# A change to a kernel

A Trainium2 kernel in Tile. Each change is traced through the code before it is run; then its result is given, and at the end why.

## The inputs

From the reference program:

~~~python
D_MODEL = 1024
BATCH = 1
SEQ = 1024
DEPTH = 1
DEC_BATCH = 8
DEC_SEQ = 8
PAST_LEN = 2048
PAGE_SIZE = 128
HEAD_DIM = 64
MIX_WIDTH = D_MODEL
GROUP_WIDTH = MIX_WIDTH // 4
RET_HEADS = GROUP_WIDTH // HEAD_DIM
RET_CHUNK = 128
ATTN_HEADS = GROUP_WIDTH // HEAD_DIM
ATTN_KV_HEADS = ATTN_HEADS // 2
ATTN_GROUP = ATTN_HEADS // ATTN_KV_HEADS
WINDOW = 128
ATTN_BLOCK = WINDOW
CONF_CH = GROUP_WIDTH
CONF_WIDTH = 31
SC_CH = GROUP_WIDTH
SC_WIDTH = 3
D_FF = 4 * D_MODEL
IN_WIDTH = 4 * GROUP_WIDTH + (ATTN_HEADS + 2 * ATTN_KV_HEADS) * HEAD_DIM + 2 * CONF_CH + 3 * SC_CH
EPS = 1e-6
kernel_name = 'hybrid_parallel_headgroup_decoder_step'
_drawn_inputs = setup_inputs
def setup_inputs(seed: int = 0) -> dict:
    key = jax.random.key(seed)
    ks = jax.random.split(key, 24)
    wb = min(WINDOW, PAST_LEN)
    def nrm(k, shape, s):
        return jax.random.normal(k, shape, jnp.float32) * s
    return {
        'x_prompt': nrm(ks[0], (BATCH, SEQ, D_MODEL), 1.0),
        'x_sample': nrm(ks[1], (DEC_BATCH, DEC_SEQ, D_MODEL), 1.0),
        'c_prompt': nrm(ks[2], (BATCH, D_MODEL), 1.0),
        'c_sample': nrm(ks[3], (DEC_BATCH, D_MODEL), 1.0),
        'state_ret': nrm(ks[4], (DEPTH, DEC_BATCH, RET_HEADS, HEAD_DIM, HEAD_DIM), 0.5),
        'cache_swa_k': nrm(ks[5], (DEPTH, DEC_BATCH, wb, ATTN_KV_HEADS, HEAD_DIM), 1.0),
        'cache_swa_v': nrm(ks[6], (DEPTH, DEC_BATCH, wb, ATTN_KV_HEADS, HEAD_DIM), 1.0),
        'state_conf': nrm(ks[7], (DEPTH, DEC_BATCH, CONF_WIDTH - 1, CONF_CH), 0.5),
        'state_sconv': nrm(ks[8], (DEPTH, DEC_BATCH, SC_WIDTH - 1, SC_CH), 1.0),
        'ada_w': nrm(ks[9], (DEPTH, D_MODEL, 6 * D_MODEL), 0.5 * D_MODEL ** -0.5),
        'ada_b': nrm(ks[10], (DEPTH, 6 * D_MODEL), 0.02),
        'norm1_g': 1.0 + nrm(ks[11], (DEPTH, D_MODEL), 0.02),
        'norm2_g': 1.0 + nrm(ks[12], (DEPTH, D_MODEL), 0.02),
        'w_in': nrm(ks[13], (DEPTH, D_MODEL, IN_WIDTH), D_MODEL ** -0.5),
        'q_norm_g': 1.0 + nrm(ks[14], (DEPTH, HEAD_DIM), 0.02),
        'k_norm_g': 1.0 + nrm(ks[15], (DEPTH, HEAD_DIM), 0.02),
        'attn_sinks': nrm(ks[16], (DEPTH, ATTN_HEADS), 0.5),
        'conf_dw': nrm(ks[17], (DEPTH, CONF_WIDTH, CONF_CH), CONF_WIDTH ** -0.5),
        'conf_ln_g': 1.0 + nrm(ks[18], (DEPTH, CONF_CH), 0.02),
        'conf_ln_b': nrm(ks[19], (DEPTH, CONF_CH), 0.02),
        'sconv_dw': nrm(ks[20], (DEPTH, SC_WIDTH, SC_CH), SC_WIDTH ** -0.5),
        'w_out': nrm(ks[21], (DEPTH, MIX_WIDTH, D_MODEL), MIX_WIDTH ** -0.5),
        'w_ff1': nrm(ks[22], (DEPTH, D_MODEL, D_FF), D_MODEL ** -0.5),
        'w_ff2': nrm(ks[23], (DEPTH, D_FF, D_MODEL), D_FF ** -0.5),
    }
def setup_inputs(seed=0):
    import zlib
    import numpy as np
    out = dict(_drawn_inputs(seed))
    spreads = {}
    factors = {'norm2_g': 6.314,
     'q_norm_g': 200.0,
     'k_norm_g': 29.382,
     'attn_sinks': 64.0,
     'conf_ln_g': 30.42,
     'conf_ln_b': 31.283,
     'state_sconv': 3.05}
    for name, (base, spread) in spreads.items():
        noise = np.random.default_rng([zlib.crc32(name.encode()), seed]).standard_normal(out[name].shape)
        drawn = base * np.exp(spread * noise) if base else spread * noise
        out[name] = jnp.asarray(drawn.astype(out[name].dtype))
    for name, factor in factors.items():
        out[name] = (out[name] * factor).astype(out[name].dtype)
    return out
~~~

## The kernel

This version passes the check below. Parts that the changes do not touch are left out, as marked.

~~~python
from contextlib import ExitStack
import numpy as np
import concourse.bass as bass
import concourse.tile as tile
from concourse import mybir
from concourse._compat import with_exitstack
F32 = mybir.dt.float32
F32R = mybir.dt.float32r
AF = mybir.ActivationFunctionType
ALU = mybir.AluOpType
AX = mybir.AxisListType
PSUM = bass.MemoryType.PSUM
P = 128
D = 1024
NT = 1088
SEQ = 1024
NB = 8
# ... lines 18 to 20 left out
CH = [(0, 384), (384, 384), (768, 320)]
PROMPT = [384, 384, 256]
G = 4
NEG = -1.0e30
# ... lines 25 to 31 stand in the diff
             "sb": 2048, "sc": 2304, "sh": 2560}
    cols = []
    for b in IN_BLOCKS:
        if b.startswith("aq"):
            g = int(b[2])
            for kv in range(2):
# ... lines 38 to 43 left out
def mixed_rows():
    rows = list(range(256))
    for g in range(2):
        for kv in range(2):
            s = 256 + (kv * 2 + g) * 64
            rows += range(s, s + 64)
    return np.array(rows + list(range(512, 1024)))
def pack(parts):
    at, where = 0, {}
    for name, a in parts:
        where[name] = (at, a.shape[1])
        at += a.shape[1]
    out = np.zeros((P, at), np.float32)
    for name, a in parts:
        s, n = where[name]
        out[: a.shape[0], s : s + n] = a
    return out, where
def shape_constants():
# ... lines 62 to 69 left out
    rmask = np.stack([np.stack([decay(P, logg[2 * pr + hh]) for pr in range(2)], 1) for hh in range(2)], 1)
    smask = np.zeros((64, 2, 2, 64))
    for hh in range(2):
# ... lines 73 to 75 left out
    def qdec(n, reps):
        out = np.zeros((P, 2, n * reps))
        for hh in range(2):
            for pr in range(2):
                out[hh * 64 : hh * 64 + 64, pr] = np.tile(np.exp((np.arange(n) + 1.0) * logg[2 * pr + hh]), reps)
        return out
    kdec = np.exp((P - 1.0 - np.arange(P))[:, None] * logg[None]) * 0.125
    kdec_s = np.tile(np.exp((7.0 - np.arange(8))[:, None] * logg[None]), (NB, 1)) * 0.125
    cdec = np.zeros((P, 2))
    cdec_s = np.zeros((P, 2))
    for hh in range(2):
# ... lines 87 to 89 left out
    own = np.zeros((64, NB))
# ... lines 91 to 94 left out
    bias = np.stack([np.where(ok, -slope[h] * dist, NEG) for h in range(4)], 1)
    dist = (np.arange(8)[:, None] + P) - np.arange(P + 8)[None, :]
    ok = (dist >= 0) & (dist <= P)
    bias_s = np.stack([np.where(ok, -slope[h] * dist, NEG) for h in range(4)], 0).reshape(32, P + 8)
# ... lines 99 to 131 stand in the diff
    DVE.memset(eps[:, 0:1], EPS)
    DVE.memset(eps[:, 1:2], EPS / 4)
# ... lines 134 to 143 stand in the diff
        return raw, lo_engine
    def weight_split(raw, lo_engine):
        hi = wp.tile([P, 1024], F32R, tag="wh", name=nm("wh"), bufs=2)
        lo = wp.tile([P, 1024], F32R, tag="wl", name=nm("wl"), bufs=2)
        ACT.copy(hi, raw)
        lo_engine.tensor_tensor(out=lo, in0=raw, in1=hi, op=ALU.subtract)
        return hi, lo
    def product(ps, hi, lo, act, ks, w0=lambda n: n * P):
        n = len(ks)
        for x, k in enumerate(ks):
            ah, al = act(k)
            wh, wl = hi[:, w0(x) : w0(x) + P], lo[:, w0(x) : w0(x) + P]
            PE.matmul(ps, wh, ah, start=x == 0, stop=False)
            PE.matmul(ps, wh, al, start=False, stop=False)
            PE.matmul(ps, wl, ah, start=False, stop=x == n - 1)
    def act_tiles():
        return [[[hp.tile([P, 4, CH[c][1]], F32R, tag=f"{p}{c}", name=nm(f"{p}{c}")) for p in ("hi", "lo")]
                 for half in range(2)] for c in range(3)]
    def act_of(tiles, c):
# ... lines 163 to 170 stand in the diff
    def modulated(tiles, c, k, src, r, a, b, t):
        hi, lo = tiles[c][k // 4]
# ... lines 173 to 180 stand in the diff
            POOL.tensor_tensor(out=sv, in0=src[:, w : w + 64], in1=r[:, w : w + 64], op=ALU.mult)
            POOL.tensor_tensor(out=s3, in0=s3, in1=a[:, k, 1:9].unsqueeze(2).to_broadcast([P, NB, NS]), op=ALU.mult)
            POOL.tensor_tensor(out=s3, in0=s3, in1=b[:, k, 1:9].unsqueeze(2).to_broadcast([P, NB, NS]), op=ALU.add)
            ACT.copy(hi[:, w : w + 64], sv)
            POOL.tensor_tensor(out=lo[:, w : w + 64], in0=sv, in1=hi[:, w : w + 64], op=ALU.subtract)
    with ExitStack() as gctx:
# ... lines 187 to 200 stand in the diff
                PE.transpose(pt[:, j * P : (j + 1) * P], flat[:, j * P : (j + 1) * P], ident)
            src = pt.rearrange("p (j g n) -> p g j n", j=4, g=4)[:, :, :, 0:9]
            dst = mod[:, s * 16 : (s + 1) * 16, :].rearrange("p (g j) n -> p g j n", g=4)
            b = ada_b[:, s * 16 : (s + 1) * 16].rearrange("p (g j) -> p g j", g=4)
            DVE.tensor_tensor(out=dst, in0=src, in1=b.unsqueeze(3).to_broadcast([P, 4, 4, 9]), op=ALU.add)
# ... lines 206 to 209 left out
        xT = A["xT"]
# ... lines 211 to 213 left out
        for k in range(8):
            st = []
            for half in range(2):
                c, p = slots[(2 * k + half) % 6]
                t = hp.tile([P, 1024], F32, tag=f"{p}{c}", name=nm("ada0"))
# ... lines 219 to 227 stand in the diff
            ps = mm_psum(w)
            for k in range(8):
                q = tmp(w)
                ACT.activation(q, M[:, k, c0 : c0 + w], AF.Square)
                PE.matmul(ps, ones, q, start=k == 0, stop=k == 7)
            r = r1_all[:, c0 : c0 + w]
            rstd(ps, w, r, tmp(w))
            r1.append(r)
# ... lines 236 to 252 stand in the diff
            for i in idx:
                fetch(i)
                ws.append(weight_split(*loaded[i]))
            for c, (c0, w) in enumerate(CH):
                for n, (hi, lo) in zip(names, ws):
                    ps = mm_psum(w)
                    product(ps, hi, lo, act_of(h, c), range(8))
                    evac(n, c, c0, w, ps)
        background = []
        def pump(n):
            for _ in range(min(n, len(background))):
                background.pop(0)()
        def ada_later(s):
            ps = misc_psum()
            for k in range(8):
                t = gp.tile([P, 2056], F32, tag="ws", name=nm("ada"), bufs=2)
                for half in range(2):
                    nc.sync.dma_start(t[:, half * 1024 : (half + 1) * 1024], A["ada_w"][s, k, half])
                ada_k(ps, lambda g: t[:, g * 512 : (g + 1) * 512], k)
            ada_finish(s, ps)
        glu = [gp.tile([P, 30 + SEQ + NB * 38], F32, tag=f"glu{j}", name=f"glu{j}") for j in range(2)]
# ... lines 274 to 279 left out
            if c == 2:
                f(ap[:, PROMPT[c] : w].rearrange("p (b q) -> p b q", b=NB), 1)
        def evac_c(n, c, c0, w, ps):
# ... lines 283 to 289 stand in the diff
                if c == 2:
                    b3 = lambda t: t[:, pw:w].rearrange("p (b q) -> p b q", b=NB)
                    DVE.tensor_tensor(out=glu_s[j][:, :, 30:38], in0=b3(ps), in1=b3(sg), op=ALU.mult)
        cdw = cmv("cdw").rearrange("p (j t) -> p j t", j=2)
# ... lines 294 to 310 stand in the diff
            t = tmp(w)
            POOL.tensor_tensor(out=t, in0=y[0], in1=y[1], op=ALU.add)
            ps = misc_psum()[:, :w]
            PE.matmul(ps, ones, t, start=True, stop=True)
            for j in range(2):
                DVE.scalar_tensor_tensor(y[j], ps, -4.0, y[j], ALU.mult, ALU.add)
            sq = [tmp(w), tmp(w)]
            for j in range(2):
                ACT.activation(sq[j], y[j], AF.Square)
            POOL.tensor_tensor(out=sq[0], in0=sq[0], in1=sq[1], op=ALU.add)
            ps = misc_psum()[:, :w]
            PE.matmul(ps, ones, sq[0], start=True, stop=True)
            r = tmp(w)
# ... lines 324 to 336 stand in the diff
            q = tmp(w)
            ACT.activation(q, ps, AF.Square)
            pv = misc_psum()[:, :w]
            PE.matmul(pv, bd, q, start=True, stop=True)
            r = tmp(w)
# ... lines 342 to 353 left out
        def values():
# ... lines 355 to 360 left out
            for q in range(2):
                pt = misc_psum()
                for j in range(4):
                    b = 4 * q + j
                    PE.transpose(pt[:8, j * P : (j + 1) * P], vT[:, SEQ + b * 8 : SEQ + b * 8 + 8], ident)
                ACT.copy(vnew[:, 4 * q : 4 * q + 4, :], pt[:8].rearrange("p (a b) -> p a b", a=4))
            nc.sync.dma_start(O["k_p"], kT[:, SEQ - P : SEQ])
            nc.sync.dma_start(O["v_p"], vtok[:, 7, :])
# ... lines 369 to 382 stand in the diff
            nk = 2 * P - lo
            k0 = max(n - 1, 0) * P
            ws = gp.tile([P, 2056], F32, tag="ws", name=nm("ws"), bufs=2)
            small = gp.tile([P, 16], F32, tag="small", name=nm("small"), bufs=2)
            s = ws[:, 0:1028].rearrange("p (h k) -> p h k", h=4)
            pT = ws[:, 1028:2052].rearrange("p (v b g q) -> p v b g q", v=2, b=2, g=2)
            pss = [misc_psum().rearrange("p (g k) -> p g k", g=2) for kv in range(2)]
            for g in range(2):
                for kv in range(2):
                    PE.matmul(pss[kv][:, g, :nk], M[kv * 64 : kv * 64 + 64, MB + g, n * P : (n + 1) * P],
                              kT[kv * 64 : kv * 64 + 64, k0 : k0 + nk], start=True, stop=True)
            POOL.tensor_copy(s[:, :, 256:257], sinks)
            for kv in range(2):
                DVE.scalar_tensor_tensor(s[:, 2 * kv : 2 * kv + 2, lo:256], pss[kv][:, :, :nk], 0.125,
# ... lines 397 to 403 stand in the diff
                for b in kbs:
                    for g in range(2):
                        PE.transpose(pt[:, b, g, :], s[:, 2 * kv + g, b * P : (b + 1) * P], ident)
                ACT.copy(pT[:, kv, kbs[0] :], pt[:, kbs[0] :])
            po = misc_psum()[:, 0:256]
            for b in kbs:
                for kv in range(2):
                    PE.matmul(po[kv * 64 : kv * 64 + 64, :], vtok[:, n - 1 + b, kv * 64 : kv * 64 + 64],
# ... lines 412 to 426 stand in the diff
                ps = misc_psum()[:, 0:136]
                for j in range(4):
# ... lines 429 to 435 stand in the diff
                PE.transpose(pt[:, 0:P], s[:, 0, 0:P], ident)
                PE.transpose(pt[:8, P : 2 * P], s[:, 0, P : P + 8], ident)
                pT = ws[:, 256:512]
                ACT.copy(pT[:, 0:P], pt[:, 0:P])
# ... lines 440 to 468 stand in the diff
            k, v = ret["k"], ret["v"]
            rows = slice(0, w)
            pt = misc_psum()[:w, :].rearrange("p (a j f) -> p a j f", a=2, j=2)
            for j in range(2):
                PE.transpose(pt[:, 0, j, :], k[j][:, t0 : t0 + w], ident)
                PE.transpose(pt[:, 1, j, :], v[j][:, t0 : t0 + w], ident)
            ws = gp.tile([P, 2056], F32, tag="ws", name=nm("ws"), bufs=2)
            kv = ws[:, 0:512].rearrange("p (a f) -> p a f", a=2)
            kd = cmv("kdec_s" if sample else "kdec")[rows]
            DVE.tensor_tensor(out=kv[rows, 0].rearrange("p (h d) -> p h d", h=4),
                              in0=pt[:, 0].rearrange("p j (h d) -> p (j h) d", h=2),
                              in1=kd.unsqueeze(2).to_broadcast([w, 4, 64]), op=ALU.mult)
            ACT.copy(kv[rows, 1], pt[:, 1].rearrange("p j f -> p (j f)"))
# ... lines 482 to 488 stand in the diff
                for hh in range(2):
                    r = slice(hh * 64, hh * 64 + 64)
# ... lines 491 to 497 stand in the diff
            s_in = ret["s_in"] if sample else ret.get("s")
            for j in range(2):
                for hh in range(2):
                    r = slice(hh * 64, hh * 64 + 64)
                    c0 = j * P + hh * 64
# ... lines 503 to 523 left out
                    DVE.scalar_tensor_tensor(s_in[:, :, j, :], s_in[:, :, j, :], cmv("cdec_s")[:, j : j + 1], pS,
                                             ALU.mult, ALU.add)
# ... lines 526 to 538 left out
                        DVE.scalar_tensor_tensor(s[:, j, :], s_in[:, j, :], cmv("cdec")[:, j : j + 1], pS[:, j, :],
                                                 ALU.mult, ALU.add)
# ... lines 541 to 546 left out
        def ret_norm(c):
            c0, w = CH[c]
            for j in range(2):
                o = M[:, MA + j, c0 : c0 + w]
                ps = misc_psum()[:, :w]
                PE.matmul(ps, cen, o, start=True, stop=True)
                sq = tmp(w)
                ACT.activation(sq, ps, AF.Square)
                ACT.copy(o, ps)
                pv = misc_psum()[:, :w]
# ... lines 557 to 568 stand in the diff
                sg[j] = (u, us)
        def evac_s(n, c, c0, w, ps):
            j = int(n[2])
            y = M[:, MD + j, c0 : c0 + w]
            if n.startswith("sc"):
# ... lines 574 to 579 left out
            if c == 2:
                b3 = lambda t: t[:, pw:w].rearrange("p (b q) -> p b q", b=NB)
                DVE.tensor_tensor(out=us[:, :, 2:10], in0=b3(ps), in1=b3(y), op=ALU.mult)
                spans.append((b3(y), lambda t: us[:, :, t : t + 8]))
                nc.sync.dma_start(O["sconv_p"][:, j], u[:, SEQ : SEQ + 2])
                nc.sync.dma_start(O["sconv_s"][:, j], us[:, :, 8:10])
            for dst, src in spans:
# ... lines 587 to 639 stand in the diff
            hi, lo = act_of(mix, c)(k)
            src = M[:, k, c0 : c0 + w]
            ACT.copy(hi, src)
            DVE.tensor_tensor(out=lo, in0=src, in1=hi, op=ALU.subtract)
        def evac_sb(n, c, c0, w, ps):
            j = int(n[2])
            y = M[:, MD + j, c0 : c0 + w]
# ... lines 647 to 653 stand in the diff
        x1 = xp.tile([P, 8, NT], F32, tag="x1", name="x1")
        def add_gated(dst, ps, c, gate, src, t):
            pw = PROMPT[c]
            DVE.scalar_tensor_tensor(dst[:, :pw], ps[:, :pw], gate[:, 0:1], src[:, :pw], ALU.mult, ALU.add)
            if c == 2:
                b3 = lambda a: a[:, pw : pw + 64].rearrange("p (b q) -> p b q", b=NB)
                DVE.tensor_tensor(out=b3(t), in0=b3(ps), in1=gate[:, 1:9].unsqueeze(2).to_broadcast([P, NB, NS]),
                                  op=ALU.mult)
                DVE.tensor_tensor(out=dst[:, pw : pw + 64], in0=t[:, pw : pw + 64], in1=src[:, pw : pw + 64], op=ALU.add)
        with ExitStack() as octx:
            op = octx.enter_context(tc.tile_pool(name="op", bufs=1))
            ssq = [op.tile([P, CH[c][1]], F32, tag=f"ssq{c}", name=f"ssq{c}") for c in range(3)]
# ... lines 666 to 674 stand in the diff
                    for m, (hi, lo) in zip(ms, ws):
# ... lines 676 to 682 stand in the diff
                            ACT.activation(ssq[c], dst, AF.Square)
                        else:
                            q = tmp2(w)
                            ACT.activation(q, dst, AF.Square)
                            POOL.tensor_tensor(out=ssq[c], in0=ssq[c], in1=q, op=ALU.add)
                        done[c] += 1
# ... lines 689 to 695 stand in the diff
                PE.matmul(ps, ones, ssq[c], start=True, stop=True)
                rstd(ps, w, r2[c], tmp2(w))
                for k in range(8):
                    modulated(h2, c, k, x1[:, k, c0 : c0 + w], r2[c], a2, mod[:, 24:32, :], tmp2(w))
        up = fctx.enter_context(tc.tile_pool(name="up", bufs=2))
        NG = FF // P // G
# ... lines 702 to 710 stand in the diff
                    ACT.activation(t, ps, AF.Relu)
                    uh, ul = u[c][0][:, b, :], u[c][1][:, b, :]
                    ACT.activation(uh, t, AF.Square)
                    DVE.tensor_tensor(out=t, in0=t, in1=t, op=ALU.mult)
                    DVE.tensor_tensor(out=ul, in0=t, in1=uh, op=ALU.subtract)
            return u
        def ff2(g, u, last):
            for mp in range(4):
                hi, lo = weight_split(*weight(A["w_ff2"][g, mp], POOL))
                for m2 in range(2):
                    m = 2 * mp + m2
                    for c, (c0, w) in enumerate(CH):
# ... lines 723 to 725 left out
                        dst = x1[:, m, c0 : c0 + w]
# ... lines 727 to 735 left out
def kernel(**inputs):
# ... lines 737 to 739 left out
    c_ = np.ascontiguousarray
    def fm(x, n):
        return c_(x.T.reshape(n, P, x.shape[0]).transpose(1, 0, 2))
    def blocks(w):
        k, n = w.shape
# ... lines 745 to 751 stand in the diff
    ]
    sk = a["attn_sinks"][0]
    mixc += [
        ("cdw", fm(a["conf_dw"][0], 2).reshape(P, -1)), ("sdw", fm(a["sconv_dw"][0], 2).reshape(P, -1)),
        ("cln_g", a["conf_ln_g"][0].reshape(2, P).T), ("cln_b", a["conf_ln_b"][0].reshape(2, P).T),
# ... lines 757 to 770 stand in the diff
        "st_sconv": c_(a["state_sconv"][0].reshape(NB, 2, 2, P).transpose(3, 2, 0, 1)),
        "st_ret": c_(a["state_ret"][0].reshape(NB, 2, 2, 64, 64).transpose(2, 3, 0, 1, 4).reshape(P, NB, 2, 64)),
        "cache_k": c_(a["cache_swa_k"][0].reshape(NB, P, P).transpose(2, 0, 1)),
        "cache_v": c_(a["cache_swa_v"][0].reshape(NB, P, P).transpose(1, 0, 2)),
    }
    outs = {
        "yT": (P, 8, NT), "ret_p": (P, 2, 64), "k_p": (P, P), "v_p": (P, P), "conf_p": (P, 2, 30), "sconv_p": (P, 2, 2),
        "ret_s": (P, NB, 2, 64), "k_s": (P, NB, P), "v_s": (P, NB, P), "conf_s": (P, 2, NB, 30), "sconv_s": (P, 2, NB, 2),
    }
    nc = bacc.Bacc("TRN2", target_bir_lowering=False, num_devices=1)
# ... lines 781 to 787 stand in the diff
    return (
        c_(y[None, :SEQ]), c_(y[SEQ:].reshape(NB, NS, D)),
        c_(o["ret_p"].reshape(2, 64, 2, 64).transpose(2, 0, 1, 3).reshape(1, 1, 4, 64, 64)),
        c_(o["k_p"].T.reshape(1, 1, P, 2, 64)), c_(o["v_p"].reshape(1, 1, P, 2, 64)),
        c_(o["conf_p"].transpose(2, 1, 0).reshape(1, 1, 30, 256)), c_(o["sconv_p"].transpose(2, 1, 0).reshape(1, 1, 2, 256)),
# ... lines 793 to 797 left out
~~~

## The check

Each version is built for the chip and then run in the instruction-level simulator with its race detector on. The run must end, and the outputs must be finite and agree with the reference within bounds. A version can fail by a data race, a semaphore race, a deadlock, NaN or inf, wrong values, a read of memory that it has not written, or a refusal by the build. The simulator fills memory that was never written with NaN and refuses most reads of bytes that still belong to an earlier tile. Tile gives a tile its slot at its first write; tiles of one tag take their slots in the order in which the code first writes them, while other ready work may be reordered; a deadlock over slots is found when the kernel is built.

## Change 1, to the kernel above

~~~diff
--- before.py
+++ after.py
@@ -25,7 +25,7 @@
 MA, MB, MC, MD = 0, 2, 4, 6
 IN_BLOCKS = (
     ["cb0", "ca0", "cb1", "ca1", "ak", "av", "aq0", "aq1"]
-    + ["rk0", "rk1", "rv0", "rv1", "rq0", "rq1", "sc0", "sh0", "sc1", "sh1", "rg0", "rg1", "sb0", "sb1"]
+    + ["rq0", "rq1", "rk0", "rk1", "sc0", "sh0", "rv0", "rv1", "sc1", "sh1", "rg0", "rg1", "sb0", "sb1"]
 )
 def in_columns():
     start = {"rq": 0, "rk": 256, "rv": 512, "rg": 768, "ak": 1280, "av": 1408, "ca": 1536, "cb": 1792,
@@ -99,33 +99,44 @@
     bias_s = np.tile(bias_s, (4, 1))
     blocks = np.kron(np.eye(2), np.ones((64, 64))) / 64.0
     first = [("ident", np.eye(P)), ("ones", np.full((P, P), 1.0 / D)), ("bd", blocks), ("cen", np.eye(P) - blocks)]
-    mix = [
+    mix = [("kdec", kdec), ("kdec_s", kdec_s), ("cdec", cdec), ("cdec_s", cdec_s), ("own", own)]
+    attn = [("bias", bias.reshape(P, -1)), ("bias_s", bias_s)]
+    ret = [
         ("rmask", rmask.reshape(P, -1)), ("smask", smask.reshape(64, -1)),
         ("qdec", qdec(P, 1).reshape(P, -1)), ("qdec_s", qdec(8, NB).reshape(P, -1)),
-        ("kdec", kdec), ("kdec_s", kdec_s), ("cdec", cdec), ("cdec_s", cdec_s), ("own", own),
-        ("bias", bias.reshape(P, -1)), ("bias_s", bias_s),
     ]
     f32 = lambda parts: [(n, np.asarray(a, np.float32)) for n, a in parts]
-    return f32(first), f32(mix)
+    return f32(first), f32(mix), f32(attn), f32(ret)
+OUT_ORDER = (4, 5, 2, 3, 6, 7, 0, 1)
 @with_exitstack
-def decoder_step(ctx: ExitStack, tc: tile.TileContext, A, O, wfirst, wmix):
+def decoder_step(ctx: ExitStack, tc: tile.TileContext, A, O, where):
     nc = tc.nc
     PE, ACT, DVE, POOL = nc.tensor, nc.scalar, nc.vector, nc.gpsimd
     cp = ctx.enter_context(tc.tile_pool(name="cp", bufs=1))
     hp = ctx.enter_context(tc.tile_pool(name="hp", bufs=2))
     wp = ctx.enter_context(tc.tile_pool(name="wp", bufs=3))
-    pp = ctx.enter_context(tc.tile_pool(name="pp", bufs=4, space=PSUM))
-    pm = ctx.enter_context(tc.tile_pool(name="pm", bufs=4, space=PSUM))
+    pp = ctx.enter_context(tc.tile_pool(name="pp", bufs=1, space=PSUM))
     serial = [0]
     def nm(s):
         serial[0] += 1
         return f"{s}_{serial[0]}"
-    def view(t, where, name, rows=P):
-        s, n = where[name]
+    def view(t, which, name, rows=P):
+        s, n = where[which][name]
         return t[:rows, s : s + n]
+    group = {"load": None, "users": []}
+    after = mybir.DependencyInfo(mybir.DependencyClass.NoSync, mybir.DependencyReason.DATA)
+    def table(name):
+        load = ACT.preload_act_table_set(name)
+        for n in group["users"]:
+            tc.add_manual_dep(load.ins, n, after, reason="table")
+        group["load"], group["users"] = load, []
+    def act(out, in_, func, **kw):
+        i = ACT.activation(out, in_, func, **kw)
+        tc.add_manual_dep(i.ins, group["load"].ins.name, after, reason="table")
+        group["users"].append(i.ins.name)
     cfirst = cp.tile([P, A["cfirst"].shape[1]], F32, tag="cfirst", name="cfirst")
     ACT.dma_start(cfirst, A["cfirst"])
-    first = lambda n: view(cfirst, wfirst, n)
+    first = lambda n: view(cfirst, "cfirst", n)
     ident, ones, bd, cen = first("ident"), first("ones"), first("bd"), first("cen")
     g1, g2, ada_b = first("g1"), first("g2"), first("ada_b")
     eps = cp.tile([P, 2], F32, tag="eps", name="eps")
@@ -134,10 +145,14 @@
     mod = cp.tile([P, 48, 9], F32, tag="mod", name="mod")
     a1 = cp.tile([P, 8, 9], F32, tag="a1", name="a1")
     a2 = cp.tile([P, 8, 9], F32, tag="a2", name="a2")
+    turn = {"mm": 0, "pm": 0}
+    def bank(kind, n=4):
+        turn[kind] += 1
+        return pp.tile([P, 512], F32, tag=f"{kind}{turn[kind] % n}", name=nm(kind))
     def mm_psum(w):
-        return pp.tile([P, 512], F32, tag="mm", name=nm("mm"))[:, :w]
+        return bank("mm")[:, :w]
     def misc_psum():
-        return pm.tile([P, 512], F32, tag="pm", name=nm("pm"))
+        return bank("pm")
     def weight(src, lo_engine):
         raw = wp.tile([P, 1024], F32, tag="w", name=nm("w"), bufs=2)
         nc.sync.dma_start(raw, src)
@@ -163,8 +178,8 @@
         return lambda k: (tiles[c][k // 4][0][:, k % 4, :], tiles[c][k // 4][1][:, k % 4, :])
     def rstd(ps, w, r, t, e=0):
         ev = EPS if e == 0 else EPS / 4
-        ACT.activation(r, ps, AF.Ln, bias=eps[:, e : e + 1])
-        ACT.activation(r, r, AF.Exp, scale=-0.5)
+        act(r, ps, AF.Ln, bias=eps[:, e : e + 1])
+        act(r, r, AF.Exp, scale=-0.5)
         DVE.scalar_tensor_tensor(t, ps, ev, r, ALU.add, ALU.mult)
         DVE.scalar_tensor_tensor(t, t, -0.5, r, ALU.mult, ALU.mult)
         DVE.scalar_tensor_tensor(r, t, 1.5, r, ALU.add, ALU.mult)
@@ -173,8 +188,13 @@
         hi, lo = hi[:, k % 4, :], lo[:, k % 4, :]
         w = PROMPT[c]
         DVE.scalar_tensor_tensor(t[:, :w], src[:, :w], a[:, k, 0:1], r[:, :w], ALU.mult, ALU.mult)
-        ACT.activation(hi[:, :w], t[:, :w], AF.Identity, bias=b[:, k, 0:1])
-        DVE.scalar_tensor_tensor(lo[:, :w], t[:, :w], b[:, k, 0:1], hi[:, :w], ALU.add, ALU.subtract)
+        if k % 2:
+            ACT.activation(t[:, :w], t[:, :w], AF.Identity, bias=b[:, k, 0:1])
+            ACT.copy(hi[:, :w], t[:, :w])
+            POOL.tensor_tensor(out=lo[:, :w], in0=t[:, :w], in1=hi[:, :w], op=ALU.subtract)
+        else:
+            ACT.activation(hi[:, :w], t[:, :w], AF.Identity, bias=b[:, k, 0:1])
+            DVE.scalar_tensor_tensor(lo[:, :w], t[:, :w], b[:, k, 0:1], hi[:, :w], ALU.add, ALU.subtract)
         if c == 2:
             sv = t[:, w : w + 64]
             s3 = sv.rearrange("p (b q) -> p b q", b=NB)
@@ -187,14 +207,16 @@
         gp = gctx.enter_context(tc.tile_pool(name="gp", bufs=1))
         M = gp.tile([P, 8, NT], F32, tag="M", name="M")
         cm = gp.tile([P, A["cmix"].shape[1]], F32, tag="cmix", name="cmix")
+        ca = gp.tile([P, A["cattn"].shape[1]], F32, tag="cm", name="cattn")
         def tmp(w=384):
             return gp.tile([P, 384], F32, tag="tmp", name=nm("tmp"), bufs=4)[:, :w]
         ct = first("ct").rearrange("p (k n) -> p k n", k=8)
         sc = cp.tile([P, 8, 32], F32, tag="sc", name="sc")
         POOL.memset(sc, 0.0)
-        ACT.activation(sc[:, :, 0:9], ct, AF.Silu)
+        table("silu_and_others")
+        act(sc[:, :, 0:9], ct, AF.Silu)
         def ada_finish(s, ps):
-            flat = gp.tile([P, 512], F32, tag="vnew", name=nm("adaf"))
+            flat = gp.tile([P, 2056], F32, tag="ws", name=nm("adaf"), bufs=2)[:, :512]
             ACT.copy(flat, ps)
             pt = misc_psum()
             for j in range(4):
@@ -219,9 +241,16 @@
                 nc.sync.dma_start(t, A["ada_w"][0, k, half])
                 st.append(t)
             ada_k(ps_ada, lambda g: st[g // 2][:, (g % 2) * 512 : (g % 2 + 1) * 512], k)
+        loaded = {}
+        def fetch(i):
+            if i < len(IN_BLOCKS) and i not in loaded:
+                loaded[i] = weight(A["w_in"][i], POOL)
+        fetch(0)
+        fetch(1)
         for c in (1, 2):
             c0, w = CH[c]
             nc.sync.dma_start(M[:, :, c0 : c0 + w], xT[:, :, c0 : c0 + w])
+        table("natural_log_exp_and_others")
         r1 = []
         r1_all = gp.tile([P, NT], F32, tag="t1", name="r1")
         for c, (c0, w) in enumerate(CH):
@@ -236,17 +265,13 @@
         ada_finish(0, ps_ada)
         DVE.scalar_tensor_tensor(a1, mod[:, 8:16, :], 1.0, g1.unsqueeze(2).to_broadcast([P, 8, 9]), ALU.add, ALU.mult)
         nc.sync.dma_start(cm, A["cmix"])
-        cmv = lambda n, rows=P: view(cm, wmix, n, rows)
+        nc.sync.dma_start(ca, A["cattn"])
+        cmv = lambda n, rows=P: view(cm, "cmix", n, rows)
         st_conf, st_sc = A["st_conf"], A["st_sconv"]
         h = act_tiles()
         for c, (c0, w) in enumerate(CH):
             for k in range(8):
                 modulated(h, c, k, M[:, k, c0 : c0 + w], r1[c], a1, mod[:, 0:8, :], tmp(w))
-        win = A["w_in"]
-        loaded = {}
-        def fetch(i):
-            if i < len(IN_BLOCKS) and i not in loaded:
-                loaded[i] = weight(win[i], POOL)
         def project(names, evac):
             idx = [IN_BLOCKS.index(n) for n in names]
             ws = []
@@ -283,7 +308,7 @@
             j = int(n[2])
             sg = M[:, MC + j, c0 : c0 + w]
             if n.startswith("cb"):
-                ACT.activation(sg, ps, AF.Sigmoid)
+                act(sg, ps, AF.Sigmoid)
             else:
                 pw = PROMPT[c]
                 DVE.tensor_tensor(out=glu[j][:, 30 + c0 : 30 + c0 + pw], in0=ps[:, :pw], in1=sg[:, :pw], op=ALU.mult)
@@ -294,17 +319,23 @@
         def conv_ops(j):
             spans = [(M[:, MC + j, s : s + 512], lambda t, s=s: glu[j][:, s + t : s + t + 512]) for s in (0, 512)]
             spans.append((M[:, MC + j, SEQ:].rearrange("p (b q) -> p b q", b=NB), lambda t: glu_s[j][:, :, t : t + 8]))
+            e, ops = DVE, background
             for t in range(31):
                 for dst, src in spans:
                     if t == 0:
-                        background.append(lambda dst=dst, src=src: DVE.tensor_scalar_mul(dst, src(0), cdw[:, j, 0:1]))
+                        ops.append(lambda dst=dst, src=src: e.tensor_scalar_mul(dst, src(0), cdw[:, j, 0:1]))
                     else:
-                        background.append(lambda dst=dst, src=src, t=t: DVE.scalar_tensor_tensor(
+                        ops.append(lambda dst=dst, src=src, t=t: e.scalar_tensor_tensor(
                             dst, src(t), cdw[:, j, t : t + 1], dst, ALU.mult, ALU.add))
         def conv_out():
             for j in range(2):
                 nc.sync.dma_start(O["conf_p"][:, j], glu[j][:, SEQ : SEQ + 30])
                 nc.sync.dma_start(O["conf_s"][:, j], glu_s[j][:, :, 8:38])
+        def conf_silu(c):
+            c0, w = CH[c]
+            for j in range(2):
+                y = M[:, MC + j, c0 : c0 + w]
+                act(y, y, AF.Silu, bias=cmv("cln_b")[:, j : j + 1], scale=cmv("cln_g")[:, j : j + 1])
         def conf_norm(c):
             c0, w = CH[c]
             y = [M[:, MC + j, c0 : c0 + w] for j in range(2)]
@@ -324,13 +355,12 @@
             rstd(ps, w, r, sq[1], 1)
             for j in range(2):
                 DVE.scalar_tensor_tensor(y[j], y[j], 0.5, r, ALU.mult, ALU.mult)
-                ACT.activation(y[j], y[j], AF.Silu, bias=cmv("cln_b")[:, j : j + 1], scale=cmv("cln_g")[:, j : j + 1])
         kT = gp.tile([P, NT], F32, tag="t1", name="kT")
         kk = gp.tile([P, NB, P + 8], F32, tag="t2", name="kk")
         vc = gp.tile([P, NB, P], F32, tag="t3", name="vc")
         vT = gp.tile([P, NT], F32, tag="t4", name="vT")
         vtok = gp.tile([P, 8, P], F32, tag="t5", name="vtok")
-        vnew = gp.tile([8, NB, P], F32, tag="vnew", name="vnew")
+        vnew = M[:8, MD, 0:1024].rearrange("p (b f) -> p b f", b=NB)
         nc.sync.dma_start(kk[:, :, 0:P], A["cache_k"])
         nc.sync.dma_start(vc, A["cache_v"])
         def head_norm(dst, ps, w, g):
@@ -369,14 +399,13 @@
             nc.sync.dma_start(O["k_s"], kk[:, :, 8:])
             nc.sync.dma_start(O["v_s"][0 : P - 8], vc[8:P])
             nc.sync.dma_start(O["v_s"][P - 8 :], vnew)
-        bias = cmv("bias").rearrange("p (h k) -> p h k", h=4)
+        bias = view(ca, "cattn", "bias").rearrange("p (h k) -> p h k", h=4)
         sinks = cmv("sinks").rearrange("p (h k) -> p h k", k=1)
         def softmax(s, small, nrow):
             DVE.tensor_reduce(out=small[:, 0:nrow], in_=s, axis=AX.X, op=ALU.max)
             DVE.tensor_scalar_mul(small[:, 4 : 4 + nrow], small[:, 0:nrow], -1.0)
             for a in range(nrow):
-                ACT.activation(s[:, a, :], s[:, a, :], AF.Exp, bias=small[:, 4 + a : 5 + a],
-                               accum_out=small[:, 8 + a : 9 + a])
+                act(s[:, a, :], s[:, a, :], AF.Exp, bias=small[:, 4 + a : 5 + a], accum_out=small[:, 8 + a : 9 + a])
             DVE.reciprocal(small[:, 12 : 12 + nrow], small[:, 8 : 8 + nrow])
         def attend(n):
             lo = 0 if n else P
@@ -397,7 +426,7 @@
                                          bias[:, 2 * kv : 2 * kv + 2, lo:], ALU.mult, ALU.add)
             softmax(s[:, :, lo:], small, 4)
             p = s[:, :, lo:256]
-            POOL.tensor_tensor(out=p, in0=p, in1=small[:, 12:16].unsqueeze(2).to_broadcast([P, 4, nk]), op=ALU.mult)
+            DVE.tensor_tensor(out=p, in0=p, in1=small[:, 12:16].unsqueeze(2).to_broadcast([P, 4, nk]), op=ALU.mult)
             kbs = range(2) if n else range(1, 2)
             for kv in range(2):
                 pt = misc_psum().rearrange("p (b g q) -> p b g q", b=2, g=2)
@@ -412,15 +441,15 @@
                               pT[:, kv, b].rearrange("p g q -> p (g q)"), start=b == kbs[0], stop=b == 1)
             ACT.copy(M[:, MB : MB + 2, n * P : (n + 1) * P], po.rearrange("p (g q) -> p g q", g=2))
         def attend_sample():
-            qz = gp.tile([P, NB, 32], F32, tag="qz", name="qz")
+            qz = M[:, MD + 1, 0:256].rearrange("p (b r) -> p b r", b=NB)
             POOL.memset(qz, 0.0)
             for g in range(2):
                 for kv in range(2):
                     r = slice(kv * 64, kv * 64 + 64)
                     POOL.tensor_copy(qz[r, :, kv * 16 + g * 8 : kv * 16 + g * 8 + 8],
                                      M[r, MB + g, SEQ:].rearrange("p (b q) -> p b q", b=NB))
-            po = misc_psum()[:, 0:256].rearrange("p (b r) -> p b r", b=NB)
             for q in range(2):
+                po = misc_psum()[:, 0:128].rearrange("p (b r) -> p b r", b=4)
                 ws = gp.tile([P, 2056], F32, tag="ws", name=nm("ws"), bufs=2)
                 small = gp.tile([P, 16], F32, tag="small", name=nm("small"), bufs=2)
                 s = ws[:, 0:137].unsqueeze(1)
@@ -429,7 +458,7 @@
                     PE.matmul(ps[32 * j : 32 * j + 32, :], qz[:, 4 * q + j, :], kk[:, 4 * q + j, :], start=True, stop=True,
                               tile_position=(0, 32 * j))
                 POOL.tensor_copy(s[:, 0, 136:137], cmv("sinks_s"))
-                DVE.scalar_tensor_tensor(s[:, 0, 0:136], ps, 0.125, cmv("bias_s"), ALU.mult, ALU.add)
+                DVE.scalar_tensor_tensor(s[:, 0, 0:136], ps, 0.125, view(ca, "cattn", "bias_s"), ALU.mult, ALU.add)
                 softmax(s, small, 1)
                 DVE.tensor_scalar_mul(s[:, 0, 0:136], s[:, 0, 0:136], small[:, 12:13])
                 pt = misc_psum()
@@ -440,29 +469,33 @@
                 ACT.copy(pT[:8, P:], pt[:8, P : 2 * P])
                 for j in range(4):
                     b = 4 * q + j
-                    PE.matmul(po[:, b, :], vc[:, b, :], pT[:, 32 * j : 32 * j + 32], start=True, stop=False)
-                    PE.matmul(po[:, b, :], vnew[:, b, :], pT[:8, P + 32 * j : P + 32 * j + 32], start=False, stop=True)
-            for kv in range(2):
-                r = slice(kv * 64, kv * 64 + 64)
-                for g in range(2):
-                    DVE.tensor_copy(M[r, MB + g, SEQ:].rearrange("p (b q) -> p b q", b=NB),
-                                    po[r, :, kv * 16 + g * 8 : kv * 16 + g * 8 + 8])
+                    PE.matmul(po[:, j, :], vc[:, b, :], pT[:, 32 * j : 32 * j + 32], start=True, stop=False)
+                    PE.matmul(po[:, j, :], vnew[:, b, :], pT[:8, P + 32 * j : P + 32 * j + 32], start=False, stop=True)
+                for kv in range(2):
+                    r = slice(kv * 64, kv * 64 + 64)
+                    for g in range(2):
+                        t0 = SEQ + 32 * q
+                        DVE.tensor_copy(M[r, MB + g, t0 : t0 + 32].rearrange("p (b q) -> p b q", b=4),
+                                        po[r, :, kv * 16 + g * 8 : kv * 16 + g * 8 + 8])
         ret = {}
         def ret_begin():
-            ret["k"] = [gp.tile([P, NT], F32, tag=f"t{1 + j}", name=f"rk{j}") for j in range(2)]
-            ret["v"] = [gp.tile([P, NT], F32, tag=f"t{4 + j}", name=f"rv{j}") for j in range(2)]
+            ret["k"] = [gp.tile([P, NT], F32, tag=f"t{t}", name=f"rk{j}") for j, t in ((0, 2), (1, 4))]
+            ret["v"] = [gp.tile([P, NT], F32, tag=f"t{t}", name=f"rv{j}") for j, t in ((0, 1), (1, 5))]
             ret["s_in"] = gp.tile([P, NB, 2, 64], F32, tag="t3", name="s_in")
             nc.sync.dma_start(ret["s_in"], A["st_ret"])
+            cr = gp.tile([P, A["cret"].shape[1]], F32, tag="cm", name="cret")
+            nc.sync.dma_start(cr, A["cret"])
+            crv = lambda n, rows=P: view(cr, "cret", n, rows)
+            ret["rmask"] = crv("rmask").rearrange("p (h j i) -> p h j i", h=2, j=2)
+            ret["smask"] = crv("smask", 64).rearrange("p (h j i) -> p h j i", h=2, j=2)
+            ret["qdec"] = crv("qdec").rearrange("p (j i) -> p j i", j=2)
+            ret["qdec_s"] = crv("qdec_s").rearrange("p (j i) -> p j i", j=2)
         def evac_r(n, c, c0, w, ps):
             j = int(n[2])
             if n.startswith("rq"):
                 ACT.copy(M[:, MA + j, c0 : c0 + w], ps)
             else:
                 ACT.copy(ret[n[1]][j][:, c0 : c0 + w], ps)
-        rmask = cmv("rmask").rearrange("p (h j i) -> p h j i", h=2, j=2)
-        smask = cmv("smask", 64).rearrange("p (h j i) -> p h j i", h=2, j=2)
-        qdec = cmv("qdec").rearrange("p (j i) -> p j i", j=2)
-        qdec_s = cmv("qdec_s").rearrange("p (j i) -> p j i", j=2)
         def ret_chunk(n):
             sample = n == 8
             t0, w = (SEQ, 64) if sample else (n * P, P)
@@ -482,7 +515,7 @@
             q = M[:, MA : MA + 2, t0 : t0 + w]
             qd = ws[:, 512 : 512 + 2 * w].rearrange("p (j i) -> p j i", j=2)
             if n:
-                POOL.tensor_tensor(out=qd, in0=q, in1=qdec_s if sample else qdec, op=ALU.mult)
+                POOL.tensor_tensor(out=qd, in0=q, in1=ret["qdec_s" if sample else "qdec"], op=ALU.mult)
             aT = []
             pa = [misc_psum()[:w, 0 : 2 * w].rearrange("p (j i) -> p j i", j=2) for hh in range(2)]
             for j in range(2):
@@ -491,7 +524,7 @@
                     PE.matmul(pa[hh][:, j, :], k[j][r, t0 : t0 + w], M[r, MA + j, t0 : t0 + w], start=True, stop=True)
             for hh in range(2):
                 a = ws[rows, 768 + 2 * w * hh : 768 + 2 * w * (hh + 1)].rearrange("p (j i) -> p j i", j=2)
-                DVE.tensor_tensor(out=a, in0=pa[hh], in1=(smask if sample else rmask)[:, hh], op=ALU.mult)
+                DVE.tensor_tensor(out=a, in0=pa[hh], in1=ret["smask" if sample else "rmask"][:, hh], op=ALU.mult)
                 aT.append(a)
             po = misc_psum()[:, 0 : 2 * w].rearrange("p (j i) -> p j i", j=2)
             pi = misc_psum()[:, 0 : 2 * w].rearrange("p (j i) -> p j i", j=2) if sample else None
@@ -557,12 +590,13 @@
                 PE.matmul(pv, bd, sq, start=True, stop=True)
                 r = tmp(w)
                 rstd(pv, w, r, sq)
-                POOL.tensor_tensor(out=o, in0=o, in1=r, op=ALU.mult)
+                POOL.tensor_tensor(out=r, in0=r, in1=gate[j][:, c0 : c0 + w], op=ALU.mult)
+                DVE.tensor_tensor(out=o, in0=o, in1=r, op=ALU.mult)
         sdw = cmv("sdw").rearrange("p (j t) -> p j t", j=2)
         sg = {}
         def short_begin():
             for j in range(2):
-                u = gp.tile([P, 2 + SEQ + NB * 10], F32, tag=f"glu{j}", name=f"u{j}")
+                u = gp.tile([P, 2 + SEQ + NB * 10], F32, tag=f"u{j}", name=f"u{j}")
                 us = u[:, 2 + SEQ :].rearrange("p (b t) -> p b t", b=NB)
                 POOL.memset(u[:, 0:2], 0.0)
                 nc.sync.dma_start(us[:, :, 0:2], st_sc[:, j])
@@ -587,53 +621,55 @@
                 DVE.tensor_scalar_mul(dst, src(0), sdw[:, j, 0:1])
                 for t in range(1, 3):
                     DVE.scalar_tensor_tensor(dst, src(t), sdw[:, j, t : t + 1], dst, ALU.mult, ALU.add)
-        for i in range(3):
-            fetch(i)
+        table("sigmoid_and_others")
         project(["cb0", "ca0"], evac_c)
         conv_ops(0)
-        fetch(4)
+        for i in range(2, 4):
+            fetch(i)
         ada_later(1)
         project(["cb1", "ca1"], evac_c)
         conv_ops(1)
         conv_out()
         pump(12)
         ada_later(2)
-        ACT.preload_act_table_set("natural_log_exp_and_others")
+        table("natural_log_exp_and_others")
         for n in ("ak", "av", "aq0", "aq1"):
             project([n], evac_ab)
-            pump(12)
+            pump(10)
         DVE.scalar_tensor_tensor(a2, mod[:, 32:40, :], 1.0, g2.unsqueeze(2).to_broadcast([P, 8, 9]), ALU.add, ALU.mult)
         values()
         attend_sample()
         for n in range(8):
             attend(n)
-            pump(3)
         ret_begin()
-        for n in ("rk0", "rk1", "rv0", "rv1", "rq0", "rq1"):
+        short_begin()
+        for n in ("rq0", "rq1", "rk0", "rk1"):
             project([n], evac_r)
             pump(12)
+        project(["sc0"], evac_s)
+        project(["sh0"], evac_s)
+        pump(12)
+        for n in ("rv0", "rv1"):
+            project([n], evac_r)
+            pump(12)
+        pump(200)
+        for c in range(3):
+            conf_norm(c)
+        table("silu_and_others")
+        for c in range(3):
+            conf_silu(c)
         for n in range(9):
             ret_chunk(n)
-            pump(3)
-        short_begin_at = len(background)
-        pump(short_begin_at)
+        project(["sc1"], evac_s)
+        project(["sh1"], evac_s)
+        gate = [gp.tile([P, NT], F32, tag=f"glu{j}", name=f"gate{j}") for j in range(2)]
+        def evac_g(n, c, c0, w, ps):
+            act(gate[int(n[2])][:, c0 : c0 + w], ps, AF.Silu)
+        for j in range(2):
+            project([f"rg{j}"], evac_g)
+        table("natural_log_exp_and_others")
         for c in range(3):
             ret_norm(c)
-        short_begin()
-        for j in range(2):
-            project([f"sc{j}"], evac_s)
-            project([f"sh{j}"], evac_s)
-        ACT.preload_act_table_set("natural_log_exp_and_others")
-        for c in range(3):
-            conf_norm(c)
-        def evac_g(n, c, c0, w, ps):
-            j = int(n[2])
-            t = tmp(w)
-            ACT.activation(t, ps, AF.Silu)
-            o = M[:, MA + j, c0 : c0 + w]
-            POOL.tensor_tensor(out=o, in0=o, in1=t, op=ALU.mult)
-        for j in range(2):
-            project([f"rg{j}"], evac_g)
         mix = act_tiles()
         def split_mixed(k, c):
             c0, w = CH[c]
@@ -647,7 +683,7 @@
             DVE.tensor_tensor(out=y, in0=ps, in1=y, op=ALU.mult)
         project(["sb0", "sb1"], evac_sb)
         for c in range(3):
-            for k in (4, 5, 2, 3, 0, 1, 6, 7):
+            for k in OUT_ORDER:
                 split_mixed(k, c)
     with ExitStack() as fctx:
         xp = fctx.enter_context(tc.tile_pool(name="xp", bufs=1))
@@ -666,9 +702,7 @@
             r2 = [op.tile([P, CH[c][1]], F32, tag=f"r2{c}", name=f"r2{c}") for c in range(3)]
             def tmp2(w):
                 return op.tile([P, 384], F32, tag="tmp2", name=nm("tmp2"), bufs=4)[:, :w]
-            order = (4, 5, 2, 3, 0, 1, 6, 7)
             done = [0, 0, 0]
-            h2 = act_tiles_late = None
             def out_blocks(ms):
                 ws = [weight_split(*weight(A["w_out"][m], DVE)) for m in ms]
                 for c, (c0, w) in enumerate(CH):
@@ -676,7 +710,7 @@
                         xs = op.tile([P, 384], F32, tag="xs", name=nm("xs"), bufs=4)[:, :w]
                         nc.sync.dma_start(xs, A["xT"][:, m, c0 : c0 + w])
                         ps = mm_psum(w)
-                        product(ps, hi, lo, act_of(mix, c), order)
+                        product(ps, hi, lo, act_of(mix, c), OUT_ORDER)
                         dst = x1[:, m, c0 : c0 + w]
                         add_gated(dst, ps, c, mod[:, 16 + m, :], xs, tmp2(w))
                         if done[c] == 0:
@@ -689,7 +723,6 @@
             for m in range(6):
                 out_blocks([m])
             out_blocks([6, 7])
-            ACT.preload_act_table_set("natural_log_exp_and_others")
             h2 = act_tiles()
             for c, (c0, w) in enumerate(CH):
                 ps = misc_psum()[:, :w]
@@ -702,9 +735,11 @@
         def ff1(g):
             u = [[up.tile([P, G, CH[c][1]], F32R, tag=f"u{p}{c}", name=nm(f"u{p}{c}")) for p in ("hi", "lo")]
                  for c in range(3)]
-            for b in range(G):
-                hi, lo = weight_split(*weight(A["w_ff1"][g * G + b], POOL))
-                for c, (c0, w) in enumerate(CH):
+            pairs = [(0, 1), (2,), (3,)] if g == 0 else [(b,) for b in range(G)]
+            for bs in pairs:
+                ws = [weight_split(*weight(A["w_ff1"][g * G + b], POOL)) for b in bs]
+                for c, b, (hi, lo) in [(c, b, w) for c in range(3) for b, w in zip(bs, ws)]:
+                    c0, w = CH[c]
                     ps = mm_psum(w)
                     product(ps, hi, lo, act_of(h2, c), range(8))
                     t = up.tile([P, 384], F32, tag="ut", name=nm("ut"), bufs=2)[:, :w]
@@ -745,7 +780,7 @@
         return c_(w.reshape(k // P, P, n // P, P).transpose(2, 1, 0, 3).reshape(n // P, P, k))
     x = np.concatenate([a["x_prompt"][0], a["x_sample"].reshape(NB * NS, D)], 0)
     cc = np.concatenate([a["c_prompt"], a["c_sample"]], 0)
-    first, mixc = shape_constants()
+    first, mixc, attn, retc = shape_constants()
     first += [
         ("g1", a["norm1_g"][0].reshape(8, P).T), ("g2", a["norm2_g"][0].reshape(8, P).T),
         ("ada_b", a["ada_b"][0].reshape(48, P).T), ("ct", fm(cc, 8).reshape(P, 72)),
@@ -757,14 +792,13 @@
         ("qg", np.tile(a["q_norm_g"][0], 2)[:, None]), ("kg", np.tile(a["k_norm_g"][0], 2)[:, None]),
         ("sinks", np.tile(sk[None], (P, 1))), ("sinks_s", np.tile(np.repeat(sk, 8), 4)[:, None]),
     ]
-    cfirst, wfirst = pack(first)
-    cmix, wmix = pack(mixc)
+    packed = {"cfirst": pack(first), "cmix": pack(mixc), "cattn": pack(attn), "cret": pack(retc)}
     f1, f2 = a["w_ff1"][0], a["w_ff2"][0]
     arrays = {
-        "xT": fm(x, 8), "cfirst": cfirst, "cmix": cmix,
+        "xT": fm(x, 8), **{n: p[0] for n, p in packed.items()},
         "ada_w": c_(a["ada_w"][0].reshape(8, P, 3, 2, 1024).transpose(2, 0, 3, 1, 4)),
         "w_in": blocks(a["w_in"][0][:, in_columns()]),
-        "w_out": c_(blocks(a["w_out"][0][mixed_rows()]).reshape(8, P, 8, P)[:, :, [4, 5, 2, 3, 0, 1, 6, 7]].reshape(8, P, D)),
+        "w_out": c_(blocks(a["w_out"][0][mixed_rows()]).reshape(8, P, 8, P)[:, :, OUT_ORDER].reshape(8, P, D)),
         "w_ff1": blocks(f1),
         "w_ff2": c_(f2.reshape(FF // (P * G), G, P, 4, 256).transpose(0, 3, 2, 1, 4).reshape(FF // (P * G), 4, P, G * 256)),
         "st_conf": c_(a["state_conf"][0].reshape(NB, 30, 2, P).transpose(3, 2, 0, 1)),
@@ -781,7 +815,7 @@
     A = {n: nc.dram_tensor("in_" + n, v.shape, F32, kind="ExternalInput").ap() for n, v in arrays.items()}
     O = {n: nc.dram_tensor("out_" + n, s, F32, kind="ExternalOutput").ap() for n, s in outs.items()}
     with tile.TileContext(nc) as tc:
-        decoder_step(tc, A, O, wfirst, wmix)
+        decoder_step(tc, A, O, {n: p[1] for n, p in packed.items()})
     got = run_bass_kernel_spmd(nc, [{"in_" + n: v for n, v in arrays.items()}], core_ids=[0]).results[0]
     o = {n: np.asarray(got["out_" + n]) for n in outs}
     y = o["yT"].transpose(2, 1, 0).reshape(NT, D)
~~~

### Trace

1. The hunks, in order.
   - `IN_BLOCKS`: order becomes rq, rk, sc0, sh0, rv, sc1, sh1, rg, sb.
   - Constants: `cmix` shrinks; `cattn` and `cret` are new, both in tag `cm`.
   - `table`/`act`: manual edges around table loads.
   - PSUM: one pool, `bufs=1`, eight rotating tags `mm0..3`, `pm0..3`.
   - `modulated`: odd `k` goes through ACT and POOL.
   - `flat` moves to tag `ws`; `vnew` and `qz` move into `M`; `fetch(0)`, `fetch(1)` come earlier.
   - `conf_silu` is split off; the `attend` product moves to DVE; `po` becomes per `q` in `attend_sample`.
   - `ret_begin`: retention tiles change tags; `cret` is loaded there.
   - `ret_norm` uses a `gate` tile in tags `glu0/1`; `u` gets tags `u0/u1`.
   - The main sequence is reordered; `OUT_ORDER` replaces literals; `ff1` pairs two blocks when `g == 0`; the host packs four tables.

2. Column order. `in_columns()` iterates `for b in IN_BLOCKS`, and `project` uses `IN_BLOCKS.index(n)`, so a name keeps its weights wherever it stands. `fetch(0)`, `fetch(1)` fill both slots of tag `w`. `project(["cb0","ca0"])` splits 0 and 1 and frees them before `fetch(2)`, `fetch(3)`. Each project after those takes its blocks in list order. Two names need two `wh` and two `wl`, and `bufs=2` holds them. No wait points forward.

3. Output order. The host takes `[:, :, OUT_ORDER]`, a sequence inside the index, so block x of a weight row is feature block `OUT_ORDER[x]`. `product(..., act_of(mix, c), OUT_ORDER)` reads weight columns at `w0(x)` and activation `k = OUT_ORDER[x]`. The pairs match, for example x=4 with k=6 on both sides.

4. Constants. `cattn` holds bias 4*256 = 1024 and bias_s 136: 1160 columns. `cret` holds rmask 512, smask 256, qdec 256, qdec_s 128: 1152 columns. The slot is 4640 bytes. `bias` and `bias_s` now go through `view(ca, "cattn", ...)`, loaded after `cm`. Names in `ret[...]` are set in `ret_begin()` before any `ret_chunk`. The cret DMA takes slot `cm` only after the last cattn read, in `attend(7)`, which precedes `ret_begin()`. That DMA can hold up only sync DMAs scheduled behind it, and no attend needs one of those.

5. Space. Removed: 9248 - 4640 = 4608 bytes of constants, `vnew` 4096, `qz` 1024, together 9728. Added: `u0`, `u1` at (2+1024+80)*4 = 4424 each, 8848 together. The pool shrinks by about 880 bytes before padding. `flat` fits in a 2056-column `ws` slot.

6. PSUM. Eight tags of one 2 KiB bank fill the 8 banks the Trainium skill gives per partition. Allocation n of a kind now waits for n-4, so does anything stay live over four later allocations?
   - `ps_ada`: the r1 loop uses `mm_psum` and `rstd` takes none; `ada_finish` adds one.
   - `attend`: two `pss`, two `pt`, then `po` on the bank of `pss[0]`, which the DVE add has already read.
   - `attend_sample`: po 0, ps 1, pt 2, po 3, ps 4, pt 5. The second `ps` waits for the first `po`, whose DVE copies now close inside the same `q` trip. Had `po` stayed shared it would have been index 0 against a fifth allocation at index 4, so the move inside the loop matters.
   - `ret_chunk(8)`: pt 0, pa 1 and 2, po 3, pi 4 (pt is read by then), then the `pS` tiles at 5 onward. `po` would collide only at index 7; the allocations for `pS` stand in left-out lines. The printed sample update covers all batches for one `j`, which suggests 5 and 6.

   No printed line makes a circular wait.

7. Accumulation in the new `po`. For each `j` a start matmul is followed at once by its stop matmul, so no group is open when the next clears the bank's bits; the Trainium skill says only bits, not data, are cleared. Shapes: `po[r, :, ...]` is 64 x 4 x 8, and `M[..., t0 : t0 + 32]` gives 4 x 8, with t0 = 1024 and 1056. `qz` was copied from all sample columns of `MB` before the first overwrite.

8. `vnew = M[:8, MD, 0:1024]` and `qz = M[:, MD + 1, 0:256]`. Does something else use slots 6 and 7 meanwhile? x in `M` is last read in `modulated`, before the projections. Next, printed `evac_s` writes `M[:, MD + j]`, first at `project(["sc0"])`, after `attend_sample()`. The store to `O["v_s"]` is an access that Tile orders against that write. `values()` fills vnew in two halves, all eight batches; `POOL.memset(qz, 0.0)` covers the rest of qz. vnew starts at partition 0, as does `pT[:8, ...]`.

9. Retention tags. t1: r1, kT, rv0; t2: kk, rk0; t3: vc, s_in; t4: vT, rk1; t5: vtok, rv1. Every predecessor ends in `values`, `attend_sample` or `attend`, all ahead of `ret_begin()`. q, k and v are all projected before `ret_chunk(0)`.

10. Convolution and gate. The background has 2*31*3 = 186 entries. Pumps take 12 + 40 + 48 + 12 + 24 = 136, and `pump(200)` drains the remaining 50, so `conf_norm` sees finished sums. `u` no longer shares `glu`, so its first write need not wait for the convolution's reads, although `short_begin()` and `sh0` now precede the drain. `gate` takes the `glu` tags after the last convolution read and `conv_out()`. `evac_g` writes all 1088 columns of each gate (384+384+320) before `ret_norm` reads them. r*gate then o*r is the same product as before.

11. Tables. Each `act` names the current load; each `table` makes the new load depend on all earlier users. Both calls pass the later instruction first, so edges run backward in program order and cannot cycle. Sets: Silu under silu, Ln/Exp under natural_log_exp, Sigmoid under sigmoid, `softmax` and `head_norm` after the return to natural_log_exp, `conf_norm` before the silu load, `conf_silu` and `evac_g` inside it, `ret_norm` and the later `rstd` after the last load. Identity, Square and Relu go outside `act`; the Trainium skill says cheap functions are in every set and names relu, copy, identity and abs among them. It does not list a set called silu_and_others.

12. `modulated`, odd k: `t = t + b` in place, `hi = copy(t)`, `lo = t - hi`, all in SBUF, legal for POOL. Columns from `w` on are untouched until the sample branch writes them. The value equals the even path's (t+b)-hi. `DVE.tensor_tensor` on `p` with a broadcast from `small` is legal and starts at the same partition.

13. `ff1`, g=0: two weight pairs fill `wh`/`wl` with `bufs=2`; the loop visits (c, b) for all six pairs, and `uh, ul` index `[:, b, :]`. Blocks 2 and 3 follow singly, so all four are written.

14. Weighing. No certain fault follows. The riskiest access is the strict bank rotation around `attend_sample` and `ret_chunk(8)`, closed in the former by the copies inside the `q` loop; the latter has unseen `pS` lines. The scratch in `M` closes on `project(["sc0"])` following `attend_sample()`. The builder's acceptance of the set name is the other remainder. The forecast is a pass.

Verdict before the run: it passes the check (chance of passing: 84 in 100).

### Result

The version passed the check.

## Why change 1 passed

A near version was refused by the build:

~~~text
ValueError: I-278: Engine Pool is invalid for TensorScalarPtr instruction. Must be DVE. A scalar_tensor_tensor runs only on the Vector engine (DVE), and the compiler refuses the program. Use nc.vector.scalar_tensor_tensor
  line 813, in kernel: decoder_step(tc, A, O, {n: p[1] for n, p in packed.items()})
  line 269, in decoder_step: modulated(h, c, k, M[:, k, c0 : c0 + w], r1[c], a1, mod[:, 0:8, :], tmp(w))
  line 192, in modulated: POOL.scalar_tensor_tensor(lo[:, :w], t[:, :w], b[:, k, 0:1], hi[:, :w], ALU.add, ALU.subtract)
~~~

From that version to this one (the hunks that bear on the fault; 5 others are left out):

~~~diff
--- before.py
+++ after.py
@@ -189,6 +189,11 @@
         w = PROMPT[c]
         DVE.scalar_tensor_tensor(t[:, :w], src[:, :w], a[:, k, 0:1], r[:, :w], ALU.mult, ALU.mult)
-        ACT.activation(hi[:, :w], t[:, :w], AF.Identity, bias=b[:, k, 0:1])
-        POOL.scalar_tensor_tensor(lo[:, :w], t[:, :w], b[:, k, 0:1], hi[:, :w], ALU.add, ALU.subtract)
+        if k % 2:
+            ACT.activation(t[:, :w], t[:, :w], AF.Identity, bias=b[:, k, 0:1])
+            ACT.copy(hi[:, :w], t[:, :w])
+            POOL.tensor_tensor(out=lo[:, :w], in0=t[:, :w], in1=hi[:, :w], op=ALU.subtract)
+        else:
+            ACT.activation(hi[:, :w], t[:, :w], AF.Identity, bias=b[:, k, 0:1])
+            DVE.scalar_tensor_tensor(lo[:, :w], t[:, :w], b[:, k, 0:1], hi[:, :w], ALU.add, ALU.subtract)
         if c == 2:
             sv = t[:, w : w + 64]
@@ -316,11 +320,11 @@
             spans = [(M[:, MC + j, s : s + 512], lambda t, s=s: glu[j][:, s + t : s + t + 512]) for s in (0, 512)]
             spans.append((M[:, MC + j, SEQ:].rearrange("p (b q) -> p b q", b=NB), lambda t: glu_s[j][:, :, t : t + 8]))
-            e = (DVE, POOL)[j]
+            e, ops = DVE, background
             for t in range(31):
                 for dst, src in spans:
                     if t == 0:
-                        background[j].append(lambda dst=dst, src=src: e.tensor_scalar_mul(dst, src(0), cdw[:, j, 0:1]))
+                        ops.append(lambda dst=dst, src=src: e.tensor_scalar_mul(dst, src(0), cdw[:, j, 0:1]))
                     else:
-                        background[j].append(lambda dst=dst, src=src, t=t: e.scalar_tensor_tensor(
+                        ops.append(lambda dst=dst, src=src, t=t: e.scalar_tensor_tensor(
                             dst, src(t), cdw[:, j, t : t + 1], dst, ALU.mult, ALU.add))
         def conv_out():
~~~

The easiest break was the engine chosen for `lo` in `modulated`. To shift work from DVE to POOL, the near version called `POOL.scalar_tensor_tensor(lo[:, :w], t[:, :w], b[:, k, 0:1], ...)`. The build refused it: "Engine Pool is invalid for TensorScalarPtr instruction. Must be DVE". That rule comes from the message.

The passing version keeps the fused form on DVE for even `k`. For odd `k`, ACT adds `b` into `t` and copies `hi`, and POOL runs only `tensor_tensor(... op=ALU.subtract)` on SBUF operands. The difference is still (t+b) minus `hi`.

The near `conv_ops` carried the same fault: `e = (DVE, POOL)[j]` called `e.scalar_tensor_tensor` for j = 1. `e, ops = DVE, background` removes it. The build stopped earlier, in `modulated`, so this second refusal was not run.

The next fragile place is PSUM rotation over four `pm` tags. With `po` taken before the `q` loop, the fifth allocation, the second `pt`, needs `po`'s bank, while `po`'s closing copies stand after that `pt`'s use: likely a slot deadlock, not run. Taking `po` inside the loop, with its copies there, closes it.

On a chip. No chip run of this version is shown, and a pass in the simulator leaves that open.

The trace in hindsight. The forecast was right. Recounted: 186 entries less 136 leaves 50, within `pump(200)`; 9728 bytes removed against 8848 added. Steps 6 and 12 decided it: step 6 found the bank collision that a shared `po` would meet, and step 12 found the POOL subtract legal, though without stating that `scalar_tensor_tensor` is confined to DVE or checking `e` in `conv_ops`. Step 6 rested on left-out lines for the `pS` banks; step 11 left the name `silu_and_others` open. The pass settles both for the build and the simulator.

To carry over. When elementwise work moves from DVE to POOL, check each instruction form against its engine: here a `tensor_tensor` may move but a `scalar_tensor_tensor` may not. When one PSUM tag becomes a rotation of single slots, count allocations up to each tile's last read.
